# A change to a kernel

A Trainium2 kernel in raw Bass. Each change is traced through the code before it is run; then its result is given, and at the end why.

## The inputs

From the reference program:

~~~python
D_MODEL = 1024
BATCH = 1
SEQ = 512
DEPTH = 2
GRID_W = 64
Q_BLOCK = 128
N_BRANCHES = 4
BRANCH_WIDTH = 256
A_Q_HEADS = 4
A_KV_HEADS = 2
A_HEAD_DIM = 64
ROPE_THETA = 10000.0
SSM_HEADS = 4
SSM_HEAD_DIM = 64
SSM_GROUPS = 2
SSM_STATE = 128
SSM_CONV = 5
SSM_CHUNK = 128
DIFF_HEADS = 4
DIFF_QK_DIM = 32
DIFF_V_DIM = 64
REL_BUCKETS = 32
REL_MAX_DIST = 128
SGU_GROUPS = 4
SGU_GROUP_DIM = 64
SGU_CHUNK = 128
N_EXPERTS = 16
EC_CAPACITY = 2
D_FF_EXPERT = 1024
PLE_DIM = 256
EPS = 1e-6
IN_SIZES = (
    A_Q_HEADS * A_HEAD_DIM, A_KV_HEADS * A_HEAD_DIM, A_KV_HEADS * A_HEAD_DIM,
    SSM_HEADS * SSM_HEAD_DIM, SSM_HEADS * SSM_HEAD_DIM,
    SSM_GROUPS * SSM_STATE, SSM_GROUPS * SSM_STATE, SSM_HEADS, SSM_HEADS,
    DIFF_HEADS * 2 * DIFF_QK_DIM, DIFF_HEADS * 2 * DIFF_QK_DIM, DIFF_HEADS * DIFF_V_DIM,
    2 * SGU_GROUPS * SGU_GROUP_DIM,
)
IN_WIDTH = sum(IN_SIZES)
CONV_CH = SSM_HEADS * SSM_HEAD_DIM + 2 * SSM_GROUPS * SSM_STATE
N_MIXERS = 2
def setup_inputs(seed=0):
    out = dict(first_inputs(seed))
    for name, value in second_inputs(seed + 1).items():
        if name != "x":
            out[name + "_2"] = value
    return out
def setup_inputs(seed=0):
    import zlib
    import numpy as np
    out = dict(_drawn_inputs(seed))
    spreads = {}
    factors = {'g_qnorm': 6.839, 'g_knorm': 6.635, 'd_skip': 2.954, 'g_ple': 3.607, 'ffn_conv_b_2': 2.77}
    for name, (base, spread) in spreads.items():
        noise = np.random.default_rng([zlib.crc32(name.encode()), seed]).standard_normal(out[name].shape)
        drawn = base * np.exp(spread * noise) if base else spread * noise
        out[name] = __import__('jax').numpy.asarray(drawn.astype(out[name].dtype))
    for name, factor in factors.items():
        out[name] = (out[name] * factor).astype(out[name].dtype)
    return out
~~~

## The kernel

This version passes the check below. Parts that the changes do not touch are left out, as marked.

~~~python
import math
from contextlib import ExitStack
import concourse.bass as bass
import numpy as np
from concourse import mybir
F32 = mybir.dt.float32
F32R = mybir.dt.float32r
ALU = mybir.AluOpType
ACT = mybir.ActivationFunctionType
AXX = mybir.AxisListType.X
P = 128
S = 512
D = 1024
TB = S // P
KT = D // P
EPS = 1e-6
DEPTH = 2
NEG = -1.0e30
CQ, CKV, CZ, CX, CB, CC, CDT = 0, 256, 512, 768, 1024, 1280, 1536
CDQ, CDK, CDV, CU, CV = 1544, 1800, 2056, 2312, 2568
# ... lines 21 to 27 stand in the diff
NCOL = _n
COLS2 = {}
_n = 0
# ... lines 31 to 35 left out
class Signal:
# ... lines 37 to 40 left out
    def inc(self):
        self.made += 1
        return self.sem, 1
    def dma(self):
        self.made += 16
        return self.sem, 16
    def ge(self, n):
        return self.sem, self.base + n
    def own(self):
        return self.sem, self.made
class Order:
    def __init__(self, eng, done):
        self.eng, self.done = eng, done
    def __call__(self, ins):
        ins.then_inc(*self.done.inc())
        self.eng.wait_ge(self.done.sem, self.done.made)
class Signals:
# ... lines 58 to 63 left out
    def stage_end(self):
        for s in self.all.values():
            s.base = s.made
# ... lines 67 to 69 left out
            def _(sp):
                for s in self.all.values():
                    sp.sem_clear(s.sem)
# ... lines 73 to 79 left out
    sig = v.sig
# ... lines 81 to 93 left out
def norm_stage(v, g_cols, xs, ahead=None, sync=None, pool=None, small=None):
    nc, sig = v.nc, v.sig
    scaled, turned, hi_done, lo_done = sig("rows_scaled"), sig("norm_turned"), sig("norm_hi"), sig("norm_lo")
    with nc.Block() as block:
        @block.sync
        def _(sp):
            if sync:
                sync(sp)
            if ahead:
                ahead.first_loads(sp)
# ... lines 104 to 133 left out
        def _(pe):
            for kt in range(KT):
                for tb in range(TB):
                    if kt == 0:
                        pe.wait_ge(*scaled.ge(tb + 1))
                    last = pe.transpose(v.ps[kt][:, tb * P:(tb + 1) * P], xs(tb)[:, kt * P:(kt + 1) * P], v.ident[:])
                last.then_inc(*turned.inc())
    sig.stage_end()
class Tile:
    def __init__(self, srcs, groups, needs=None, pre_act=None, pre_dve=None):
        self.srcs, self.groups, self.needs, self.pre_act, self.pre_dve = srcs, groups, needs, pre_act, pre_dve
        self.elems = max(at + int(np.prod(s.shape[1:])) for at, s in srcs)
# ... lines 146 to 152 left out
        nc, sig = v.nc, v.sig
# ... lines 154 to 171 left out
    def ge(self, s, n):
        return s.sem, self.start[s] + n
    def load(self, sp, n):
        for at, src in self.tiles[n].srcs:
# ... lines 176 to 199 left out
        nc, sig = v.nc, v.sig
# ... lines 201 to 212 left out
            def _(sp):
                for n in range(self.loads_before, len(tiles)):
                    if n >= RAW:
                        sp.wait_ge(*self.ge(self.lo_made, n - RAW + 1))
                    self.load(sp, n)
# ... lines 218 to 277 left out
def w_rows(w, c0, n, k0=0, kt=KT):
    return w[k0:k0 + kt * P, c0:c0 + n].rearrange("(k p) c -> p k c", p=P)
def features_out(v, col, cols, act=None, dve=None):
    return Group([((kt * cols + col, P), h_slices(v, kt)) for kt in range(KT)], S, act, dve)
def tokens_out(v, tb, cols, n, act=None, dve=None):
# ... lines 283 to 297 left out
    def __init__(self, scores, keys, value, row, qb, bias=None, close=None, bank=0, closes=False):
        self.scores, self.keys, self.value, self.row, self.qb, self.bias, self.bank, self.closes = scores, keys, value, row, qb, bias, bank, closes
def attention_stage(v, units, n_soft, take_out, scale2=None, head_rows=None, before=None):
    nc, sig = v.nc, v.sig
    N = len(units)
# ... lines 303 to 305 left out
        def sb(name, shape):
            return ctx.enter_context(nc.sbuf_tensor(v.name(name), shape, F32))
# ... lines 308 to 317 left out
        scored, maxed, exped, normed, turned, copied, pv_done, out_taken = (
            sig("scores_ready"), sig("max_ready"), sig("exp_ready"), sig("probs_ready"), sig("probs_turned"),
            sig("turned_copied"), sig("pv_done"), sig("heads_taken"))
        row_sum, row_sb = sig("head_row_sum"), sig("head_row_ready")
        per_head = TB
        block = ctx.enter_context(nc.Block())
# ... lines 324 to 431 left out
def feature_norm_stage(v, jobs, ahead=None):
    nc, sig = v.nc, v.sig
    ctx = ExitStack()
    with ctx:
        def sb(name):
            return ctx.enter_context(nc.sbuf_tensor(v.name(name), [P, S], F32))
        nb = max(len(j[0]) for j in jobs)
        N, RS = len(jobs), 8
# ... lines 440 to 443 left out
        block = ctx.enter_context(nc.Block())
# ... lines 445 to 483 left out
        def _(pe):
            for n, (ins, outs, gains, extra, ones, width) in enumerate(jobs):
                pe.wait_ge(*squared.ge(counts[n + 1]))
                for i in range(len(ins)):
                    last = pe.matmul(v.ps[n % 8][:], ones, sq[n % 2][i][:], start=(i == 0), stop=(i == len(ins) - 1))
                last.then_inc(*summed.inc())
        @block.vector
        def _(dve):
# ... lines 492 to 499 left out
            for n, (ins, outs, gains, extra, ones, width) in enumerate(jobs):
                dve.wait_ge(*rstd.ge(n + 1))
                for i, (a, o) in enumerate(zip(ins, outs)):
                    dst = buffer(n, i) if isinstance(o, tuple) else o
                    if extra is None:
                        dve.scalar_tensor_tensor(out=dst, in0=a, scalar=gains[i], in1=rs[n % RS][:], op0=ALU.mult, op1=ALU.mult).then_inc(*out_f.inc())
                    else:
                        order(dve.scalar_tensor_tensor(out=dst, in0=a, scalar=gains[i], in1=rs[n % RS][:], op0=ALU.mult, op1=ALU.mult))
                        dve.tensor_tensor(dst, dst, extra[i], ALU.mult).then_inc(*out_f.inc())
# ... lines 509 to 514 left out
def split_stage(v, jobs, ahead=None):
    nc, sig = v.nc, v.sig
    hi_done, lo_done = sig("split_hi"), sig("split_lo")
    with nc.Block() as block:
# ... lines 519 to 521 left out
        def _(act):
            for src, hi, lo in jobs:
                act.activation(hi, src, ACT.Copy).then_inc(*hi_done.inc())
            if ahead:
                ahead.first_high(act)
        @block.vector
        def _(dve):
            for n, (src, hi, lo) in enumerate(jobs):
                dve.wait_ge(*hi_done.ge(n + 1))
                dve.tensor_tensor(lo, src, hi.bitcast(F32), ALU.subtract).then_inc(*lo_done.inc())
            if ahead:
                ahead.first_rest(dve)
    sig.stage_end()
class SmallValues:
    def __init__(self, v):
        self.v = v
        self.cols_loaded, self.prods, self.exps = v.sig("cols_loaded"), v.sig("lambda_sums"), v.sig("lambda_exps")
    def load(self, sp):
        sp.dma_start(self.v.cols[:], self.v.io["cols"][self.v.layer, :, :].rearrange("a p c -> p (a c)")).then_inc(*self.cols_loaded.dma())
    def act(self, act):
        v, c, prods, exps = self.v, self.v.col, self.prods, self.exps
# ... lines 543 to 549 stand in the diff
        dve.wait_ge(*self.cols_loaded.ge(16))
        lv = c("lam_vec")
        for i in range(2):
            order(dve.tensor_tensor(v.lam_tmp[:], lv[:, i * 64:i * 64 + 32], lv[:, i * 64 + 32:i * 64 + 64], ALU.mult))
            dve.tensor_reduce(v.small[:, i:i + 1], v.lam_tmp[:], AXX, ALU.add).then_inc(*prods.inc())
            dve.wait_ge(*prods.ge(i + 1))
        dve.tensor_scalar(v.gq[:], c("g_q"), 64.0 ** -0.5, None, ALU.mult)
        dve.tensor_scalar(v.gdiff[:], c("g_diff"), c("lam_init")[:, 1:2], None, ALU.mult)
    def dve_lambda(self, dve):
        v, c = self.v, self.v.col
        order = Order(dve, v.sig("dve_order"))
        dve.wait_ge(*self.exps.ge(3))
        order(dve.tensor_tensor(v.small[:, 4:5], v.small[:, 3:4], v.small[:, 2:3], ALU.subtract))
        order(dve.tensor_tensor(v.neg_lam[:], v.small[:, 4:5], c("lam_init")[:, 0:1], ALU.subtract))
def ssm_stage(v, conv, dt_rows, z, y_hi_lo):
    nc, sig = v.nc, v.sig
    xh, bt, ct = conv[0:2], conv[2:4], conv[4:6]
    c = v.col
    ctx = ExitStack()
# ... lines 569 to 708 stand in the diff
    with ctx:
        def sb(name, shape, dt=F32):
            return ctx.enter_context(nc.sbuf_tensor(v.name(name), shape, dt))
# ... lines 712 to 720 left out
        loaded, turned, copied, mixed, biased, hi_done = (sig("sgu_loaded"), sig("sgu_turned"), sig("sgu_copied"), sig("sgu_mixed"), sig("sgu_biased"), sig("sgu_hi"))
        tables, swapped, roped = sig("rope_tables_loaded"), sig("rope_swapped"), sig("rope_done")
        with nc.Block() as block:
            @block.sync
            def _(sp):
                sp.dma_start(cos[:], v.io["c_cos"]).then_inc(*tables.dma())
                sp.dma_start(sin[:], v.io["c_sin"]).then_inc(*tables.dma())
                sp.dma_start(ws[:], v.io["w_spatial_t"][layer, :, :, :].rearrange("a p g t -> p (a g) t")).then_inc(*loaded.dma())
                sp.dma_start(bs[:], v.io["b_spatial_r"][layer, :, :, :].rearrange("a p g t -> p (a g) t")).then_inc(*loaded.dma())
            @block.tensor
            def _(pe):
                for i in range(2):
                    for b in range(TB):
                        last = pe.transpose(v.ps[i][:, b * P:(b + 1) * P], vn[i][:, b * P:(b + 1) * P], v.ident[:])
                    last.then_inc(*turned.inc())
# ... lines 736 to 758 left out
            def _(pool):
                for h in range(4):
                    r = (1 - h % 2) * 64
                    pool.memset(k_pad[h][r:r + 64, :], 0.0)
# ... lines 763 to 781 left out
def relative_bias_stage(v):
    nc, sig = v.nc, v.sig
    W = 1024
    scratch = nc.dram_tensor("rel_scratch", [4, P * W], F32, kind="Internal").ap()
    ctx = ExitStack()
    with ctx:
# ... lines 788 to 791 left out
        with nc.Block() as block:
            @block.sync
            def _(sp):
# ... lines 795 to 802 left out
                for h in range(4):
                    src = scratch[h:h + 1, 127:127 + P * (W - 1)].rearrange("a (p w) -> p (a w)", w=W - 1)[:, 0:896]
# ... lines 805 to 808 left out
            def _(pe):
                pe.wait_ge(*tables.ge(32))
                for h in range(4):
                    for c in range(2):
                        pe.matmul(v.ps[2 * h + c][:], table[:, h, :], onehot[:, c * S:(c + 1) * S], start=True, stop=True).then_inc(*made.inc())
            @block.scalar
            def _(act):
                for i in range(8):
                    act.wait_ge(*made.ge(i + 1))
                    act.activation(wide[:, i // 2, (i % 2) * S:(i % 2 + 1) * S], v.ps[i][:], ACT.Copy).then_inc(*copied.inc())
            @block.vector
            def _(dve):
                dve.memset(v.eps[:], EPS)
                dve.memset(v.ones_row[:], 1.0)
    sig.stage_end()
def mixer(v):
    nc, sig, layer = v.nc, v.sig, v.layer
    w_in = v.io["w_in"][layer, :, :].rearrange("a k n -> (a k) n")
    c = v.col
    outer = ExitStack()
    with outer:
# ... lines 830 to 834 left out
        with ExitStack():
            def sb(scope, name, shape, dt=F32):
                return scopes[scope].enter_context(nc.sbuf_tensor(v.name(name), shape, dt))
            z = sb("b", "z", [P, 2, S])
            xbc = sb("b", "xbc", [P, 6, S + 4])
            dt_rows = sb("b", "dt_rows", [8, S])
# ... lines 841 to 865 left out
            tiles = [
                Tile([(0, w_rows(w_in, CQ, 256))], [features_out(v, b * P, 256, copy_to(q[:, b, :])) for b in range(2)]),
                Tile([(0, w_rows(w_in, CKV, 256))], [features_out(v, 0, 256, copy_to(k[:]))] + [
                    Group([(h_slices(v, kt, tb * P, P), (kt * 256 + P, P)) for kt in range(KT)], P, copy_to(val[:, tb, :])) for tb in range(TB)]),
                Tile([(0, w_rows(w_in, CZ, 256))], [features_out(v, b * P, 256, silu_to(z[:, b, :])) for b in range(2)]),
            ] + [
# ... lines 872 to 878 stand in the diff
                Tile([(0, w_rows(w_in, CU, 256))], [features_out(v, b * P, 256, gelu_to(uv[:, b, :])) for b in range(2)]),
                Tile([(0, w_rows(w_in, CV, 256))], [features_out(v, b * P, 256, gelu_to(uv[:, 2 + b, :])) for b in range(2)]),
            ]
            with ExitStack() as p_ctx:
# ... lines 883 to 885 left out
                def convolve(i):
                    def pre(dve):
                        dve.wait_ge(*took.ge(2 * i + 2))
                        for b in range(2):
# ... lines 890 to 893 left out
                            for j in range(1, 5):
                                ins = dve.scalar_tensor_tensor(out=acc, in0=xbc[:, k, j:j + S], scalar=cw[:, 5 * k + j:5 * k + j + 1], in1=acc, op0=ALU.mult, op1=ALU.add)
                                if j < 4:
                                    v.order(ins)
                            ins.then_inc(*conv_done.inc())
# ... lines 899 to 913 left out
            k_pad = [scopes["d"].enter_context(nc.sbuf_tensor(v.name(f"k_pad{h}"), [P, S], F32)) for h in range(4)]
            sgu_rope_stage(v, [uv[:, i, :] for i in range(4)], layer, branch(3), q, k[:], k_pad)
            with ExitStack() as c_ctx:
                o = c_ctx.enter_context(nc.sbuf_tensor(v.name("o_c"), [P, 2, S], F32))
                units = [Unit([[(dq[:, h // 2, qb * P:(qb + 1) * P], dk_pad[:, h // 2, (h % 2) * 2 + j, :], 0, S)] for j in range(2)], S,
                              lambda kb, h=h: dval[:, kb, h * 64:(h + 1) * 64], (h % 2) * 64, qb,
                              bias=v.rel[:, h, 384 - qb * P:384 - qb * P + S], closes=(h % 2 == 1 and qb == TB - 1))
# ... lines 921 to 923 left out
            with ExitStack() as a_ctx:
                o = a_ctx.enter_context(nc.sbuf_tensor(v.name("o_a"), [P, 2, S], F32))
                units = [Unit([[(q[:, h // 2, qb * P:(qb + 1) * P], k_pad[h][:], 0, S)]], S,
# ... lines 927 to 935 left out
        with ExitStack() as m_ctx:
            m_hi = m_ctx.enter_context(nc.sbuf_tensor(v.name("merged_hi"), [P, KT, S], F32R))
            m_lo = m_ctx.enter_context(nc.sbuf_tensor(v.name("merged_lo"), [P, KT, S], F32R))
            with ExitStack() as g_ctx:
                gate = [g_ctx.enter_context(nc.sbuf_tensor(v.name(f"gate{i}"), [P, S], F32)) for i in range(5)]
                acc = [g_ctx.enter_context(nc.sbuf_tensor(v.name(f"macc{i}"), [P, S], F32)) for i in range(2)]
# ... lines 942 to 966 left out
def moe(v):
    nc, sig, layer = v.nc, v.sig, v.layer
    NE, CAP = 16, 64
# ... lines 970 to 973 left out
        def sb(name, shape, dt=F32):
            return ctx.enter_context(nc.sbuf_tensor(v.name(name), shape, dt))
# ... lines 976 to 992 left out
        def tmp(name, shape, dt=F32):
# ... lines 994 to 1001 left out
        loaded, split_hi, split_lo, logits, nmax, exped, normed, turned, t_copied, slots, slots_turned = (
            sig("router_loaded"), sig("router_hi"), sig("router_lo"), sig("router_logits"), sig("router_max"), sig("router_exp"),
            sig("affinity_ready"), sig("affinity_turned"), sig("affinity_t_copied"), sig("slots_ready"), sig("slots_turned"))
# ... lines 1005 to 1206 left out
            def _(dve):
                vector_pick(dve, 0)
                vector_weight(dve, 0)
                vector_pair(dve, 0, False)
                with dve.Fori(1, NP - 1) as i:
                    vector_pair(dve, i, False)
                vector_pair(dve, NP - 1, True)
            @block.scalar
            def _(act):
                scalar_pick_rows(act, 0)
                scalar_pick_scatter(act, 0)
                scalar_pair(act, 0, False)
                with act.Fori(1, NP - 1) as i:
                    scalar_pair(act, i, False)
                scalar_pair(act, NP - 1, True)
# ... lines 1222 to 1233 left out
    nc, sig, layer = v.nc, v.sig, v.layer
# ... lines 1235 to 1270 left out
    nc, sig = v.nc, v.sig
# ... lines 1272 to 1277 left out
        def sb(name, dt=F32):
            return ctx.enter_context(nc.sbuf_tensor(v.name(name), [P, S], dt))
# ... lines 1280 to 1283 left out
        silued, y_done, hi_done, lo_done = sig("ffn_silu"), sig("ffn_product"), sig("ffn_hi"), sig("ffn_lo")
# ... lines 1285 to 1330 left out
        order = []
# ... lines 1332 to 1338 left out
        for kind, s in order:
# ... lines 1340 to 1348 left out
        for n, (kind, s) in enumerate(order):
# ... lines 1350 to 1355 left out
    nc, sig = v.nc, v.sig
# ... lines 1357 to 1362 left out
            def sb(name, shape, dt=F32):
                return ctx.enter_context(nc.sbuf_tensor(v.name(name), shape, dt))
# ... lines 1365 to 1405 left out
                def _(act):
                    act.wait_ge(*d_sig.ge(1))
                    act.activation(t[1][:], t[1][:], ACT.Exp, scale=-1.0).then_inc(*a_sig.inc())
                    act.wait_ge(*a_sig.ge(1))
                    act.activation(t[2][:], t[1][:], ACT.Ln, bias=v.ones_row[0:H, 0:1]).then_inc(*a_sig.inc())
# ... lines 1411 to 1423 left out
    nc, sig = v.nc, v.sig
# ... lines 1425 to 1432 left out
            def sb(name, shape, dt=F32):
                return ctx.enter_context(nc.sbuf_tensor(v.name(name), shape, dt))
# ... lines 1435 to 1439 left out
                def _(act):
                    act.wait_ge(*lbs.ge(1))
                    act.activation(lb[:, 0, :], lb[:, 0, :], ACT.Exp).then_inc(*exps.inc())
                    act.activation(lb[:, 1, :], lb[:, 1, :], ACT.Exp).then_inc(*exps.inc())
# ... lines 1444 to 1634 left out
def gained_norm_stage(v, gains, dst, store=False, loads=()):
    nc, sig = v.nc, v.sig
    with ExitStack() as ctx:
# ... lines 1638 to 1640 left out
        with nc.Block() as block:
            @block.sync
            def _(sp):
# ... lines 1644 to 1648 left out
                if store:
                    for tb in range(TB):
                        sp.wait_ge(*ready.ge(tb + 1))
                        sp.dma_start(v.out[tb * P:(tb + 1) * P, :], dst[:, tb, :]).then_inc(*stored.dma())
                    sp.wait_ge(*stored.ge(16 * TB))
            @block.scalar
            def _(act):
                mean_square_roots(v, lambda tb: xs[:, tb, :], act=act)
            @block.vector
            def _(dve):
                mean_square_roots(v, lambda tb: xs[:, tb, :], dve=dve)
                dve.wait_ge(*loaded.ge(16))
                for tb in range(TB):
                    dve.scalar_tensor_tensor(out=dst[:, tb, :], in0=v.x[:, tb, :], scalar=v.rstd[:, tb:tb + 1], in1=g[:],
                                             op0=ALU.mult, op1=ALU.mult).then_inc(*ready.inc())
    sig.stage_end()
def program(nc, io, out, parts="mefhg"):
    v = Env()
    v.nc, v.io, v.out = nc, io, out
# ... lines 1668 to 1673 left out
    with ctx:
        v.sig = Signals(nc, ctx)
        def sb(n, shape, dt=F32):
            return ctx.enter_context(nc.sbuf_tensor(n, shape, dt))
        v.ps = [ctx.enter_context(nc.psum_tensor(f"bank{i}", [P, S], F32)) for i in range(8)]
        v.x = sb("x", [P, TB, D])
        v.h_hi, v.h_lo = sb("h_hi", [P, KT, S], F32R), sb("h_lo", [P, KT, S], F32R)
        v.ident, v.blk64, v.ones, v.rot, v.mask = (sb(n, [P, P]) for n in ("identity", "ones_by_64", "ones", "rope_swap", "causal_mask"))
        v.tri = sb("triangles", [P, 2, P])
        v.iota64, v.ones_row, v.eps = sb("iota64", [P, 64]), sb("ones_row", [P, S]), sb("eps", [P, 1])
        v.ssq, v.rms, v.rstd = sb("sum_squares", [P, TB]), sb("rms", [P, TB]), sb("rstd", [P, TB])
        v.const_loads = [(v.x[:], io["x"].rearrange("(b p) d -> p b d", p=P))] + [(t[:], io[n]) for t, n in (
            (v.ident, "c_ident"), (v.blk64, "c_blk64"), (v.ones, "c_ones"), (v.rot, "c_rot"), (v.mask, "c_mask"), (v.tri, "c_tri"),
            (v.iota64, "c_iota64"))]
        first = ExitStack()
        with first:
            def sb1(n, shape):
# ... lines 1691 to 1697 stand in the diff
            with nc.Fori(0, DEPTH) as layer:
                v.layer, v.layer_at = bass.ds(layer, 1), layer
                v.small_values = SmallValues(v)
# ... lines 1701 to 1703 left out
                        def _(sp):
                            v.small_values.load(sp)
                            sp.wait_ge(*v.small_values.cols_loaded.ge(16))
# ... lines 1707 to 1714 left out
        v.cols = sb("cols_second", [P, NCOL2])
# ... lines 1716 to 1727 left out
def shape_constants():
    i = np.arange(P)
    t = np.arange(S)
    f32 = np.float32
# ... lines 1732 to 1737 stand in the diff
    rot = np.zeros((P, P))
    for base in range(0, P, 32):
        for j in range(16):
# ... lines 1741 to 1754 left out
def laid_out(inp):
    f32 = np.float32
    L = DEPTH
    io = {}
    for n in ("w_in", "w_branch", "w_branch_gate", "w_out", "w_router", "w_exp_gate", "w_exp_up", "w_exp_down", "w_ple_gate", "w_ple",
              "att_w_in_2", "att_w_out_2", "hgrn_w_in_2", "hgrn_w_out_2", "ffn_w_up_2", "ffn_w_down_2"):
        io[n] = inp[n]
# ... lines 1762 to 1771 left out
    cols = np.zeros((L, P, NCOL), f32)
    def put(n, a):
        at, wd = COLS[n]
        cols[:, :a.shape[1], at:at + wd] = a
# ... lines 1776 to 1778 left out
    put("g_q", np.tile(inp["g_qnorm"], (1, 2))[:, :, None])
    put("g_k", np.tile(inp["g_knorm"], (1, 2))[:, :, None])
    put("conv_w", np.transpose(inp["conv_w"].reshape(L, 5, 6, P), (0, 3, 2, 1)).reshape(L, P, 30))
    put("conv_b", by_block(inp["conv_b"]))
    put("d_skip", by_block(np.repeat(inp["d_skip"], 64, axis=1)))
    put("g_ssm", by_block(inp["g_ssm"]))
# ... lines 1785 to 1791 stand in the diff
    put("lam_init", np.repeat(np.stack([init, 1.0 - init], 1)[:, None, :].astype(f32), P, axis=1))
    io["cols"] = cols
    cols2 = np.zeros((P, NCOL2), f32)
    def put2(n, a):
        at, wd = COLS2[n]
# ... lines 1797 to 1808 left out
def kernel(**inputs):
# ... lines 1810 to 1813 left out
    io = {n: nc.dram_tensor(f"in_{n}", a.shape, mybir.dt.from_np(a.dtype), kind="ExternalInput").ap() for n, a in data.items()}
# ... lines 1815 to 1818 left out
~~~

## The check

Each version is built for the chip and then run in the instruction-level simulator with its race detector on. The run must end, and the outputs must be finite and agree with the reference within bounds. A version can fail by a data race, a semaphore race, a deadlock, NaN or inf, wrong values, a read of memory that it has not written, or a refusal by the build. The simulator fills memory that was never written with NaN and refuses most reads of bytes that still belong to an earlier tile.

## Change 1, to the kernel above

~~~diff
--- before.py
+++ after.py
@@ -21,7 +21,7 @@
 COLS = {}
 _n = 0
 for _name, _w in (("g_mix", 8), ("g_moe", 8), ("g_ple", 8), ("g_q", 1), ("g_k", 1), ("conv_w", 30), ("conv_b", 6),
-                  ("d_skip", 2), ("g_ssm", 2), ("g_diff", 1), ("g_sgu", 2), ("dt_bias", 1), ("a_log", 1),
+                  ("d_skip", 2), ("g_ssm", 2), ("g_diff", 1), ("g_sgu", 2), ("dt_bias", 1), ("a_log", 8),
                   ("lam_vec", 128), ("lam_init", 2)):
     COLS[_name] = (_n, _w)
     _n += _w
@@ -543,7 +543,7 @@
         act.wait_ge(*prods.ge(2))
         act.activation(v.small[:, 2:3], v.small[:, 0:1], ACT.Exp).then_inc(*exps.inc())
         act.activation(v.small[:, 3:4], v.small[:, 1:2], ACT.Exp).then_inc(*exps.inc())
-        act.activation(v.expa[0:8, :], c("a_log")[0:8, :], ACT.Exp).then_inc(*exps.inc())
+        act.activation(v.expa[:], c("a_log"), ACT.Exp).then_inc(*exps.inc())
     def dve_sums(self, dve):
         v, c, prods = self.v, self.v.col, self.prods
         order = Order(dve, v.sig("dve_order"))
@@ -569,140 +569,237 @@
     with ctx:
         def sb(name, shape, dt=F32):
             return ctx.enter_context(nc.sbuf_tensor(v.name(name), shape, dt))
-        dt = sb("dt", [P, S])
-        dta = sb("dta", [P, S])
-        tmp = [sb(f"dt_tmp{i}", [8, S]) for i in range(3)]
-        sums = [[sb(f"sums{d}{b}", [P, S]) for b in range(TB)] for d in range(2)]
-        cols = sb("sum_cols", [P, 3, TB, 8])
-        x_tok = sb("x_tok", [P, TB, 256])
-        gt = [[sb(f"gt{g}{b}", [P, S]) for b in range(TB)] for g in range(2)]
-        prepared = sig("ssm_rows_zeroed")
+        u, e1, l1, r1, dt, dta = (sb(n, [P, TB, 8]) for n in ("dt_raw", "dt_exp", "dt_log", "dt_rest", "dt", "dta"))
+        decays = sb("ssm_decays", [P, 64])
+        to_end = [decays[:, 16 * d:16 * d + 16].rearrange("p (b h) -> p b h", b=TB) for d in range(2)]
+        chunk_decay = decays[:, 32:64]
+        x_tok, b_tok = sb("x_tok", [P, TB, 256]), sb("b_tok", [P, TB, 256])
+        x_dt, x_end = [[sb(f"{n}{d}", [P, TB, 256]) for d in range(2)] for n in ("x_dt", "x_end")]
+        gm = [[sb(f"g_masked{g}{d}", [P, S]) for d in range(2)] for g in range(2)]
+        NL, NE, NW = 3, 3, 3
+        steps_in = [sb(f"decay_steps{i}", [P, TB, P]) for i in range(NL)]
+        decay = [sb(f"decay{i}", [P, S]) for i in range(NE)]
+        wgt = [sb(f"weights{i}", [P, S]) for i in range(NW)]
+        from_start = [sb(f"from_start{j}", [P, S]) for j in range(4)]
+        prev = [sb(f"prev_state{j}", [P, 3, P]) for j in range(4)]
+        off = [sb(f"y_off{j}", [P, S]) for j in range(4)]
+        y = [sb(f"y{g}", [P, S]) for g in range(2)]
+        strict = sb("strict_triangles", [P, 2, P])
+        dt_turned, dt_sig, act_sig, dta_ok = sig("dt_turned"), sig("ssm_dve"), sig("ssm_act"), sig("dta_ready")
+        x_turned, b_turned, x_copied, b_copied = sig("ssm_x_turned"), sig("ssm_b_turned"), sig("ssm_x_copied"), sig("ssm_b_copied")
+        g_done, g_masked, sums_done, decays_ok, x_dt_ok, x_end_ok = (
+            sig("ssm_g"), sig("ssm_g_masked"), sig("decay_sums"), sig("decays_ready"), sig("x_dt_ready"), sig("x_end_ready"))
+        steps_ok, rows_done, rows_exp, w_ok, y_done = sig("decay_steps_ready"), sig("decay_rows"), sig("decay_exp"), sig("weights_ready"), sig("y_summed")
+        s_done, s_ok, off_done, off_ok = sig("states_summed"), sig("states_ready"), sig("y_off_summed"), sig("y_off_ready")
+        items = [(j, kind) for j in range(4) for kind in (0, 1, 2)]
+        N = len(items)
+        items_of_unit = [t for t in range(N) if items[t][1] < 2]
+        def units_before(t):
+            return sum(kind < 2 for _, kind in items[:t])
+        def chunks(d):
+            return (0, 1, 2) if d == 0 else (3, 2, 1)
+        def rows_bank(t):
+            return v.ps[1 + t % 2]
+        strict_loaded = sig("strict_loaded")
         with nc.Block() as block:
-            dt_sig, act_sig, turned, taken, g_done = sig("ssm_dve"), sig("ssm_act"), sig("ssm_turned"), sig("ssm_taken"), sig("ssm_g")
+            @block.sync
+            def _(sp):
+                sp.dma_start(strict[:], v.io["c_strict"]).then_inc(*strict_loaded.dma())
             @block.gpsimd
             def _(pool):
-                for a in [dt] + sums[0] + sums[1]:
-                    pool.memset(a[:], 0.0).then_inc(*prepared.inc())
+                pool.wait_ge(*strict_loaded.ge(16))
+                pool.wait_ge(*dta_ok.ge(1))
+                for t, (j, kind) in enumerate(items):
+                    if kind < 2:
+                        n, d, h = units_before(t), j % 2, 2 * (j // 2) + kind
+                        if n >= NL:
+                            pool.wait_ge(*rows_done.ge(items_of_unit[n - NL] + 1))
+                        pool.tensor_tensor(steps_in[n % NL][:], strict[:, d:d + 1, :].to_broadcast([P, TB, P]),
+                                           dta[:, :, 4 * d + h:4 * d + h + 1].to_broadcast([P, TB, P]), ALU.mult).then_inc(*steps_ok.inc())
             @block.vector
             def _(dve):
                 order = Order(dve, sig("dve_order"))
-                t0, t1, t2 = tmp[0][:], tmp[1][:], tmp[2][:]
-                order(dve.tensor_scalar(t0, dt_rows, c("dt_bias")[0:8, :], None, ALU.add))
-                dve.scalar_tensor_tensor(out=t1, in0=t0, scalar=-1.0, in1=t0, op0=ALU.mult, op1=ALU.max).then_inc(*dt_sig.inc())
+                dve.wait_ge(*dt_turned.ge(1))
+                order(dve.tensor_copy(u[:], v.ps[0][:, 0:32].rearrange("p (b c) -> p b c", b=TB)))
+                dve.scalar_tensor_tensor(out=r1[:], in0=u[:], scalar=-1.0, in1=u[:], op0=ALU.mult, op1=ALU.max).then_inc(*dt_sig.inc())
                 dve.wait_ge(*act_sig.ge(1))
-                dve.tensor_scalar(t2, t1, 1.0, None, ALU.add).then_inc(*dt_sig.inc())
+                dve.tensor_scalar(r1[:], e1[:], 1.0, None, ALU.add).then_inc(*dt_sig.inc())
                 dve.wait_ge(*act_sig.ge(2))
-                order(dve.tensor_scalar(t2, t2, 1.0, 1e-30, ALU.subtract, ALU.max))
-                order(dve.reciprocal(t2, t2))
-                order(dve.tensor_tensor(t2, t2, t1, ALU.mult))
-                order(dve.tensor_tensor(t2, t2, dta[0:8, :], ALU.mult))
-                order(dve.tensor_scalar(t0, t0, 0.0, None, ALU.max))
-                dve.wait_ge(*prepared.ge(9))
-                order(dve.tensor_tensor(dt[0:8, :], t0, t2, ALU.add))
-                order(dve.tensor_scalar(dta[0:8, :], dt[0:8, :], v.expa[0:8, :], -1.0, ALU.mult, ALU.mult))
-                for b in range(TB):
-                    lo, hi = b * P, (b + 1) * P
-                    dve.tensor_tensor_scan(sums[0][b][0:8, lo:S], dta[0:8, lo:S], v.ones_row[0:8, lo:S], 0.0, ALU.add, ALU.mult).then_inc(*dt_sig.inc())
-                    rev = slice(hi - 1, None, -1)
-                    dve.tensor_tensor_scan(sums[1][b][0:8, rev], dta[0:8, rev], v.ones_row[0:8, 0:hi], 0.0, ALU.add, ALU.mult).then_inc(*dt_sig.inc())
-                dve.wait_ge(*turned.ge(1))
-                dve.tensor_scalar(cols[:, 0:2, :, :], v.ps[0][:, 0:64].rearrange("p (a b c) -> p a b c", a=2, b=TB), -1.0, None, ALU.mult)
-                dve.tensor_copy(cols[:, 2, :, :], v.ps[0][:, 64:96].rearrange("p (b c) -> p b c", b=TB))
+                order(dve.tensor_scalar(r1[:], r1[:], 1.0, 1e-30, ALU.subtract, ALU.max))
+                order(dve.reciprocal(r1[:], r1[:]))
+                order(dve.tensor_tensor(r1[:], r1[:], e1[:], ALU.mult))
+                order(dve.tensor_tensor(r1[:], r1[:], l1[:], ALU.mult))
+                order(dve.tensor_scalar(u[:], u[:], 0.0, None, ALU.max))
+                order(dve.tensor_tensor(dt[:], u[:], r1[:], ALU.add))
+                dve.scalar_tensor_tensor(out=dta[:], in0=dt[:], scalar=-1.0, in1=v.expa[:].unsqueeze(1).to_broadcast([P, TB, 8]),
+                                         op0=ALU.mult, op1=ALU.mult).then_inc(*dta_ok.inc())
+                dve.wait_ge(*x_copied.ge(2))
+                for d in range(2):
+                    dve.tensor_tensor(x_dt[d][:].rearrange("p b (h q) -> p b h q", h=4), x_tok[:].rearrange("p b (h q) -> p b h q", h=4),
+                                      dt[:, :, 4 * d:4 * d + 4].unsqueeze(3).to_broadcast([P, TB, 4, 64]), ALU.mult).then_inc(*x_dt_ok.inc())
+                for g in range(2):
+                    for d in range(2):
+                        dve.wait_ge(*g_done.ge(g + 1))
+                        dve.tensor_tensor(gm[g][d][:].rearrange("p (b l) -> p b l", b=TB), v.ps[3 + g][:].rearrange("p (b l) -> p b l", b=TB),
+                                          v.tri[:, d:d + 1, :].to_broadcast([P, TB, P]), ALU.mult).then_inc(*g_masked.inc())
+                dve.wait_ge(*decays_ok.ge(1))
+                dve.wait_ge(*x_dt_ok.ge(2))
+                for d in range(2):
+                    dve.tensor_tensor(x_end[d][:].rearrange("p b (h q) -> p b h q", h=4), x_dt[d][:].rearrange("p b (h q) -> p b h q", h=4),
+                                      to_end[d].unsqueeze(3).to_broadcast([P, TB, 4, 64]), ALU.mult).then_inc(*x_end_ok.inc())
+                dve.wait_ge(*g_masked.ge(4))
+                def weigh(t):
+                    j, kind = items[t]
+                    n = units_before(t)
+                    dve.wait_ge(*rows_exp.ge(t + 1))
+                    if n >= NW:
+                        dve.wait_ge(*y_done.ge(n - NW + 1))
+                    dve.tensor_tensor(wgt[n % NW][:], decay[n % NE][:], gm[j // 2][j % 2][:], ALU.mult).then_inc(*w_ok.inc())
+                def carry(j):
+                    g, d = divmod(j, 2)
+                    dve.wait_ge(*s_done.ge(j + 1))
+                    src = v.ps[5 + j % 2]
+                    order(dve.tensor_copy(prev[j][:, 0, :], src[:, 0:P]))
+                    for m in (1, 2):
+                        for hh in range(2):
+                            at = chunks(d)[m] * 8 + 4 * d + 2 * g + hh
+                            q = slice(hh * 64, hh * 64 + 64)
+                            ins = dve.scalar_tensor_tensor(out=prev[j][:, m, q], in0=prev[j][:, m - 1, q], scalar=chunk_decay[:, at:at + 1],
+                                                           in1=src[:, m * P + hh * 64:m * P + hh * 64 + 64], op0=ALU.mult, op1=ALU.add)
+                            if m == 1 or hh == 0:
+                                order(ins)
+                    ins.then_inc(*s_ok.inc())
+                def take_off(j):
+                    d = j % 2
+                    lo, hi = (P, S) if d == 0 else (0, S - P)
+                    dve.wait_ge(*off_done.ge(j + 1))
+                    dve.wait_ge(*rows_exp.ge(3 * j + 3))
+                    dve.tensor_tensor(off[j][:, lo:hi], v.ps[7 - 7 * (j % 2)][:, lo:hi], from_start[j][:, lo:hi], ALU.mult).then_inc(*off_ok.inc())
+                def finish(g):
+                    dve.wait_ge(*y_done.ge(4 * g + 4))
+                    order(dve.scalar_tensor_tensor(out=y[g][:], in0=xh[g], scalar=c("d_skip")[:, g:g + 1], in1=v.ps[3 + g][:], op0=ALU.mult, op1=ALU.add))
+                    dve.wait_ge(*off_ok.ge(2 * g + 2))
+                    order(dve.tensor_tensor(y[g][:, P:S], y[g][:, P:S], off[2 * g][:, P:S], ALU.add))
+                    order(dve.tensor_tensor(y[g][:, 0:S - P], y[g][:, 0:S - P], off[2 * g + 1][:, 0:S - P], ALU.add))
+                    order(dve.tensor_tensor(y[g][:], y[g][:], z[g], ALU.mult))
+                for j in range(4):
+                    weigh(3 * j)
+                    weigh(3 * j + 1)
+                    carry(j)
+                    if j >= 1:
+                        take_off(j - 1)
+                    if j == 3:
+                        finish(0)
+                take_off(3)
+                finish(1)
             @block.scalar
             def _(act):
+                for i in range(2):
+                    act.wait_ge(*x_turned.ge(i + 1))
+                    act.activation(x_tok[:, :, i * P:(i + 1) * P], v.ps[1 + i][:].rearrange("p (b c) -> p b c", b=TB), ACT.Copy).then_inc(*x_copied.inc())
                 act.wait_ge(*dt_sig.ge(1))
-                act.activation(tmp[1][:], tmp[1][:], ACT.Exp, scale=-1.0).then_inc(*act_sig.inc())
+                act.activation(e1[:], r1[:], ACT.Exp, scale=-1.0).then_inc(*act_sig.inc())
                 act.wait_ge(*dt_sig.ge(2))
-                act.activation(dta[0:8, :], tmp[2][:], ACT.Ln).then_inc(*act_sig.inc())
-                for i in range(2):
-                    act.wait_ge(*g_done.ge(i + 1))
-                    act.activation(x_tok[:, :, i * P:(i + 1) * P], v.ps[1 + i][:].rearrange("p (b c) -> p b c", b=TB), ACT.Copy)
+                act.activation(l1[:], r1[:], ACT.Ln).then_inc(*act_sig.inc())
                 for g in range(2):
-                    for b in range(TB):
-                        k = g * TB + b
-                        act.wait_ge(*g_done.ge(3 + k))
-                        act.activation(gt[g][b][:], v.ps[3 + k % 4][:], ACT.Copy).then_inc(*taken.inc())
+                    act.wait_ge(*b_turned.ge(g + 1))
+                    act.activation(b_tok[:, :, g * P:(g + 1) * P], v.ps[5 + g][:].rearrange("p (b c) -> p b c", b=TB), ACT.Copy).then_inc(*b_copied.inc())
+                act.wait_ge(*sums_done.ge(1))
+                act.activation(decays[:], v.ps[0][:, 32:96], ACT.Exp).then_inc(*decays_ok.inc())
+                for t, (j, kind) in enumerate(items):
+                    act.wait_ge(*rows_done.ge(t + 1))
+                    n = units_before(t)
+                    if kind < 2 and n >= NE:
+                        act.wait_ge(*w_ok.ge(n - NE + 1))
+                    dst = decay[n % NE] if kind < 2 else from_start[j]
+                    act.activation(dst[:], rows_bank(t)[:], ACT.Exp).then_inc(*rows_exp.inc())
             @block.tensor
             def _(pe):
+                for b in range(TB):
+                    last = pe.transpose(v.ps[0][:, b * 8:b * 8 + 8], dt_rows[:, b * P:(b + 1) * P], v.ident[0:8, 0:8])
+                last.then_inc(*dt_turned.inc())
                 for i in range(2):
                     for b in range(TB):
                         last = pe.transpose(v.ps[1 + i][:, b * P:(b + 1) * P], xh[i][:, b * P:(b + 1) * P], v.ident[:])
+                    last.then_inc(*x_turned.inc())
+                for g in range(2):
+                    for b in range(TB):
+                        last = pe.matmul(v.ps[3 + g][:, b * P:(b + 1) * P], bt[g][:, b * P:(b + 1) * P], ct[g][:, b * P:(b + 1) * P], start=True, stop=True)
                     last.then_inc(*g_done.inc())
                 for g in range(2):
                     for b in range(TB):
-                        k = g * TB + b
-                        if k >= 4:
-                            pe.wait_ge(*taken.ge(k - 3))
-                        pe.matmul(v.ps[3 + k % 4][:], bt[g][:, b * P:(b + 1) * P], ct[g], start=True, stop=True).then_inc(*g_done.inc())
-                pe.wait_ge(*dt_sig.ge(2 + 2 * TB))
-                for b in range(TB):
-                    for a, src in enumerate((sums[0][b], sums[1][b], dt)):
-                        last = pe.matmul(v.ps[0][:, (a * TB + b) * 8:(a * TB + b) * 8 + 8], src[:, b * P:(b + 1) * P], v.ident[:, 0:8], start=True, stop=True)
-                last.then_inc(*turned.inc())
+                        last = pe.transpose(v.ps[5 + g][:, b * P:(b + 1) * P], bt[g][:, b * P:(b + 1) * P], v.ident[:])
+                    last.then_inc(*b_turned.inc())
+                pe.wait_ge(*dta_ok.ge(1))
+                pe.wait_ge(*strict_loaded.ge(16))
+                for d in range(2):
+                    pe.matmul(v.ps[0][:, 32 + 16 * d:48 + 16 * d], strict[:, d, :], dta[:, :, 4 * d:4 * d + 4], start=True, stop=True)
+                pe.matmul(v.ps[0][:, 64:96], v.ones[:], dta[:], start=True, stop=True).then_inc(*sums_done.inc())
+                def rows(t):
+                    j, kind = items[t]
+                    g, d = divmod(j, 2)
+                    if t < 2:
+                        pe.wait_ge(*x_copied.ge(2))
+                    else:
+                        pe.wait_ge(*rows_exp.ge(t - 1))
+                    n = units_before(t)
+                    if kind < 2:
+                        pe.wait_ge(*steps_ok.ge(n + 1))
+                    for b in range(TB):
+                        out = rows_bank(t)[:, b * P:(b + 1) * P]
+                        if kind < 2:
+                            last = pe.matmul(out, steps_in[n % NL][:, b, :], v.tri[:, d, :], start=True, stop=True)
+                        else:
+                            for hh in range(2):
+                                at = 4 * d + 2 * g + hh
+                                last = pe.matmul(out[hh * 64:hh * 64 + 64, :], dta[:, b, at:at + 1].to_broadcast([P, 64]), v.tri[:, d, :], start=True, stop=True)
+                    last.then_inc(*rows_done.inc())
+                def products(t):
+                    j, kind = items[t]
+                    g, d = divmod(j, 2)
+                    n, h = units_before(t), 2 * g + kind
+                    pe.wait_ge(*w_ok.ge(n + 1))
+                    if n == 0:
+                        pe.wait_ge(*g_masked.ge(4))
+                        pe.wait_ge(*x_dt_ok.ge(2))
+                    for b in range(TB):
+                        last = pe.matmul(v.ps[3 + g][kind * 64:kind * 64 + 64, b * P:(b + 1) * P], x_dt[d][:, b, h * 64:(h + 1) * 64],
+                                         wgt[n % NW][:, b * P:(b + 1) * P], start=(d == 0 and b == 0), stop=(d == 1 and b == TB - 1))
+                    last.then_inc(*y_done.inc())
+                def states(j):
+                    g, d = divmod(j, 2)
+                    if j == 0:
+                        pe.wait_ge(*b_copied.ge(2))
+                    if d == j:
+                        pe.wait_ge(*x_end_ok.ge(d + 1))
+                    if j >= 2:
+                        pe.wait_ge(*s_ok.ge(j - 1))
+                    for m, b in enumerate(chunks(d)):
+                        last = pe.matmul(v.ps[5 + j % 2][:, m * P:(m + 1) * P], b_tok[:, b, g * P:(g + 1) * P], x_end[d][:, b, g * P:(g + 1) * P], start=True, stop=True)
+                    last.then_inc(*s_done.inc())
+                def from_states(j):
+                    g, d = divmod(j, 2)
+                    pe.wait_ge(*s_ok.ge(j + 1))
+                    if j == 1:
+                        pe.wait_ge(*decays_ok.ge(1))
+                    if j >= 2:
+                        pe.wait_ge(*off_ok.ge(j - 1))
+                    for m, b in enumerate(chunks(d)):
+                        to = b + 1 - 2 * d
+                        last = pe.matmul(v.ps[7 - 7 * (j % 2)][:, to * P:(to + 1) * P], prev[j][:, m, :], ct[g][:, to * P:(to + 1) * P], start=True, stop=True)
+                    last.then_inc(*off_done.inc())
+                for t in range(N + 3):
+                    if t < N:
+                        rows(t)
+                    if t < N and items[t][1] == 1:
+                        states(items[t][0])
+                    if t >= 2 and t - 2 < N and items[t - 2][1] < 2:
+                        products(t - 2)
+                    if t >= 4 and t % 3 == 1:
+                        from_states(t // 3 - 1)
+                from_states(3)
         sig.stage_end()
-        NA, NW = 4, 3
-        arg = [sb(f"decay{i}", [P, S]) for i in range(NA)]
-        wgt = [sb(f"weights{i}", [P, S]) for i in range(NW)]
-        r_ps = [v.ps[0], v.ps[1], v.ps[4]]
-        units = [(h, b, d) for h in range(4) for b in range(TB) for d in range(2)]
-        rows_done, arg_done, exp_done, masked, w_done, y_done = (
-            sig("decay_rows"), sig("decay_args"), sig("decay_exp"), sig("decay_masked"), sig("weights_ready"), sig("y_summed"))
-        with nc.Block() as block:
-            def span(b, d):
-                return (b * P, S) if d == 0 else (0, (b + 1) * P)
-            @block.tensor
-            def _(pe):
-                for i in range(len(units) + 3):
-                    if i < len(units):
-                        h, b, d = units[i]
-                        lo, hi = span(b, d)
-                        if i >= len(r_ps):
-                            pe.wait_ge(*arg_done.ge(i - len(r_ps) + 1))
-                        pe.matmul(r_ps[i % 3][:, lo:hi], v.ident[:, d * 4 + h:d * 4 + h + 1].to_broadcast([P, P]), sums[d][b][:, lo:hi], start=True, stop=True).then_inc(*rows_done.inc())
-                    if i >= 3:
-                        h, b, d = units[i - 3]
-                        lo, hi = span(b, d)
-                        pe.wait_ge(*w_done.ge(i - 2))
-                        pe.matmul(v.ps[2 + h // 2][(h % 2) * 64:(h % 2) * 64 + 64, lo:hi], x_tok[:, b, h * 64:(h + 1) * 64], wgt[(i - 3) % NW][:, lo:hi],
-                                  start=(b == 0 and d == 0), stop=(b == TB - 1 and d == 1)).then_inc(*y_done.inc())
-            @block.vector
-            def _(dve):
-                order = Order(dve, sig("dve_order"))
-                for i in range(len(units) + 2):
-                    if i < len(units):
-                        h, b, d = units[i]
-                        lo, hi = span(b, d)
-                        dve.wait_ge(*rows_done.ge(i + 1))
-                        if i >= NA:
-                            dve.wait_ge(*w_done.ge(i - NA + 1))
-                        dve.tensor_scalar(arg[i % NA][:, lo:hi], r_ps[i % 3][:, lo:hi], cols[:, d, b, d * 4 + h:d * 4 + h + 1], 0.0, ALU.add, ALU.min).then_inc(*arg_done.inc())
-                    if i >= 2:
-                        t = i - 2
-                        h, b, d = units[t]
-                        lo, hi = span(b, d)
-                        dve.wait_ge(*exp_done.ge(t + 1))
-                        a = arg[t % NA]
-                        order(dve.tensor_tensor(a[:, b * P:(b + 1) * P], a[:, b * P:(b + 1) * P], v.tri[:, d, :], ALU.mult))
-                        if t >= NW:
-                            dve.wait_ge(*y_done.ge(t - NW + 1))
-                        dve.scalar_tensor_tensor(out=wgt[t % NW][:, lo:hi], in0=a[:, lo:hi], scalar=cols[:, 2, b, d * 4 + h:d * 4 + h + 1],
-                                                 in1=gt[h // 2][b][:, lo:hi], op0=ALU.mult, op1=ALU.mult).then_inc(*w_done.inc())
-            @block.scalar
-            def _(act):
-                for i, (h, b, d) in enumerate(units):
-                    lo, hi = span(b, d)
-                    act.wait_ge(*arg_done.ge(i + 1))
-                    act.activation(arg[i % NA][:, lo:hi], arg[i % NA][:, lo:hi], ACT.Exp).then_inc(*exp_done.inc())
-        sig.stage_end()
-        with nc.Block() as block:
-            @block.vector
-            def _(dve):
-                order = Order(dve, sig("dve_order"))
-                for i in range(2):
-                    order(dve.scalar_tensor_tensor(out=wgt[i][:], in0=xh[i], scalar=c("d_skip")[:, i:i + 1], in1=v.ps[2 + i][:], op0=ALU.mult, op1=ALU.add))
-                    order(dve.tensor_tensor(wgt[i][:], wgt[i][:], z[i], ALU.mult))
-        sig.stage_end()
-        feature_norm_stage(v, [([wgt[0][:], wgt[1][:]], y_hi_lo, [c("g_ssm")[:, i:i + 1] for i in range(2)], None, v.ones[:], 256)])
+        feature_norm_stage(v, [([y[0][:], y[1][:]], y_hi_lo, [c("g_ssm")[:, i:i + 1] for i in range(2)], None, v.ones[:], 256)])
 def sgu_rope_stage(v, u_v, layer, o_hi_lo, q, k, k_pad):
     nc, sig = v.nc, v.sig
     ctx = ExitStack()
@@ -872,7 +969,7 @@
                 Tile([(0, w_rows(w_in, c0, 256))], [features_out(v, b * P, 256, None, dcopy_to(xbc[:, 2 * i + b, 2:S + 2])) for b in range(2)])
                 for i, c0 in enumerate((CX, CB, CC))
             ] + [
-                Tile([(0, w_rows(w_in, CDT, P))], [features_out(v, 0, P, lambda act, ps: act.activation(dt_rows[:], ps[0:8, :], ACT.Copy))]),
+                Tile([(0, w_rows(w_in, CDT, P))], [features_out(v, 0, P, lambda act, ps: act.activation(dt_rows[:], ps[0:8, :], ACT.Identity, bias=c("dt_bias")[0:8, :]))]),
                 Tile([(0, w_rows(w_in, CDQ, 256))], [features_out(v, b * P, 256, scaled_query(b)) for b in range(2)]),
                 Tile([(0, w_rows(w_in, CDK, 256))], [features_out(v, b * P, 256, padded_keys(b)) for b in range(2)]),
                 Tile([(0, w_rows(w_in, CDV, 256))], [tokens_out(v, tb, 256, 256, copy_to(dval[:, tb, :])) for tb in range(TB)]),
@@ -1691,7 +1788,7 @@
                 return first.enter_context(nc.sbuf_tensor(n, shape, F32))
             v.rel, v.cols = sb1("rel_bias", [P, 4, 896]), sb1("cols", [P, NCOL])
             v.lam_tmp, v.small, v.neg_lam, v.gq, v.gdiff, v.expa = (sb1("lam_tmp", [P, 32]), sb1("small", [P, 8]), sb1("neg_lam", [P, 1]),
-                                                                   sb1("gq", [P, 1]), sb1("gdiff", [P, 1]), sb1("exp_a", [P, 1]))
+                                                                   sb1("gq", [P, 1]), sb1("gdiff", [P, 1]), sb1("exp_a", [P, 8]))
             relative_bias_stage(v)
             v.col = lambda n: v.cols[:, COLS[n][0]:COLS[n][0] + COLS[n][1]]
             v.sig.clear()
@@ -1732,6 +1829,7 @@
     out = {"c_ident": np.eye(P), "c_blk64": (i[:, None] // 64 == i[None, :] // 64), "c_ones": np.ones((P, P)),
            "c_mask": np.where(i[None, :] > i[:, None], NEG, 0.0),
            "c_tri": np.stack([i[None, :] >= i[:, None], i[None, :] <= i[:, None]], 1),
+           "c_strict": np.stack([i[None, :] < i[:, None], i[None, :] > i[:, None]], 1),
            "c_chunk_tri": (i[None, :] >= i[:, None]) & (i[:, None] // 64 == i[None, :] // 64),
            "c_chunk_mask": np.broadcast_to(t % 64 != 0, (P, S)),
            "c_iota64": np.broadcast_to(np.arange(64), (P, 64))}
@@ -1785,7 +1883,7 @@
     put("g_diff", np.tile(inp["g_diff"], (1, 2))[:, :, None])
     put("g_sgu", by_block(inp["g_sgu"]))
     put("dt_bias", np.concatenate([inp["dt_bias_f"], inp["dt_bias_b"]], 1)[:, :, None])
-    put("a_log", np.concatenate([inp["a_log_f"], inp["a_log_b"]], 1)[:, :, None])
+    put("a_log", np.repeat(np.concatenate([inp["a_log_f"], inp["a_log_b"]], 1)[:, None, :], P, axis=1))
     lam = np.concatenate([inp[f"lambda_{n}"] for n in ("q1", "k1", "q2", "k2")], 1)
     put("lam_vec", np.repeat(lam[:, None, :], P, axis=1))
     init = np.array([0.8 - 0.6 * math.exp(-0.3 * i) for i in range(L)])
~~~

### Trace

1. Hunks in order.
- `a_log` widens from 1 to 8 columns in `COLS`, and `expa` becomes `[P, 8]`. `put("a_log", ...)` fills all 128 partitions, and the ACT `Exp` covers the whole tile.
- `ssm_stage` is rewritten. It has new tiles `u..dta`, `decays`, `b_tok`, `x_dt`, `x_end`, `gm`, `steps_in`, `decay`, `wgt`, `from_start`, `prev`, `off`, `y` and `strict`. All eight PSUM banks are used, and there are about 25 signals, in one block.
- `feature_norm_stage` now takes `y[0]`, `y[1]`.
- The `dt_rows` copy becomes `Identity` with bias `dt_bias`.
- `c_strict` is a new constant input.

2. `a_log` and `expa`. `put` writes `[L, 128, 8]` into a width of 8, and `COLS` is addressed by name, so the later offsets shift together. Broadcast over chunks, `expa[:].unsqueeze(1)` gives `[P, 4, 8]`, which matches `dta`. The bias `c("dt_bias")[0:8, :]` is `[8, 1]`. The columns are loaded in the layer loop, and `dve_sums` begins with `dve.wait_ge(*self.cols_loaded.ge(16))`. Closed.

3. dt arithmetic. `u` comes from the transposes in ps[0][:, 0:32]. `r1` is |u|, `e1 = exp(-|u|)`, `r1 = 1 + e1` and `l1 = ln(r1)`. Then `r1` becomes (1/(r1-1))·e1·l1 and `dt = max(u, 0) + r1`. This is the old formula. Each in-place step is wrapped in `order(...)`, and the ACT exchanges are guarded by `dt_sig` 1, 2 and `act_sig` 1, 2. Closed.

4. Decay algebra. For d=0, `strict[k, m]` is 1 for m<k and `tri[k, l]` is 1 for l>=k. The rows matmul therefore gives the sum over m<k<=l, which is the segment decay. For d=1 it gives l<=k<m. `gm` masks the other triangle. `to_end` uses `strict[:, d]` against `dta`, the sum after m. `chunk_decay` column `chunk*8 + 4d + 2g + hh` matches ps[0] columns 64:96. `from_start` sums `dta` through `tri`, inclusive. `to = b + 1 - 2 * d` gives 1,2,3 and 2,1,0, which are the column ranges that `take_off` reads. The values agree.

5. Operand forms. `to_broadcast` on POOL reads only SBUF. The matmul moving operand `dta[:, :, 4 * d:4 * d + 4]` is `[P, 4, 4]` against an output of `[P, 16]`; the element counts agree, and whether the builder asks for equal ranks is not printed. No 32-bit PSUM rule is broken.

6. PSUM accumulation in ps[3+g]. The matmul with `start=(d == 0 and b == 0)` writes only columns 0:128. Do b=1..3 add to stale G values? The Trainium skill's PSUM page says that the first matmul clears the written bits of the whole bank on its quadrants, so b=1..3 overwrite. `kind` 0 and 1 lie in different quadrants. At d=1 the bits are set and the products add. PE waits for `g_masked.ge(4)` before the first product, so the G values have been read. Closed.

7. Rows and buffers. Banks ps[1], ps[2]: t=0,1 wait for `x_copied` 2, and t=5 waits for `rows_exp` 4, so item 3 (same bank) has been read. `steps_in` at n=3 waits for `rows_done` of item 1. `decay` at n=3 waits for `w_ok` 1, and `wgt` at n=3 waits for `y_done` 1. At n=7 these are rows_done 8, w_ok 5 and y_done 5. All match slot n-3.

8. States. ps[5], ps[6]: j=0 waits for `b_copied` 2, j=2 for `s_ok` 1 and j=3 for `s_ok` 2. `if d == j` takes x_end_ok 1 at j=0 and 2 at j=1. In `carry`, the last instruction alone is not ordered, and it carries `s_ok`. Closed.

9. Deadlock. PE at t=4 runs rows(4), states(1), from_states(0), which needs `s_ok` 1; carry(0) follows weigh(0), weigh(1), which need rows_exp 2. At t=5, products(3) needs w_ok 3, from weigh(3), which needs rows_exp 4. At t=7, from_states(1) needs s_ok 2 after weigh(4), which needs y_done 1. At t=8, products(6) needs w_ok 5, behind take_off(0) (off_done 1, rows_exp 3). At t=10, from_states(2) needs s_ok 3 and off_ok 1. At t=11, products(9) needs w_ok 7, behind take_off(1) (off_done 2, rows_exp 6). No cycle appears.

10. How many times is `from_states` called? `N = 12`, and the loop is `for t in range(N + 3)`, so t = 0..14. The condition `if t >= 4 and t % 3 == 1` holds at t = 4, 7, 10 and 13, with `t // 3 - 1` = 0, 1, 2 and 3. So t=13 already issues `from_states(3)`. The line after the loop, `from_states(3)`, issues it a second time.

11. What orders the second call? Its waits are `s_ok.ge(4)` and `off_ok.ge(2)`. Both were met by the first call, so it adds no ordering. It writes `v.ps[7 - 7 * 1]`, which is ps[0], at columns 256:384, 128:256 and 0:128, and raises `off_done` to 5. On the vector queue, `take_off(3)` waits for `off_done.ge(4)`, met by the first call, and then reads `v.ps[0][:, 0:384]`. The second set of PE writes needs `off_ok.ge(4)` to come after that read, or the read needs `off_done.ge(5)`; neither line exists. The PE write and DVE read overlap in the same bytes, bank and quadrants. The PSUM page calls a TensorE write beside a VectorE read of one bank and quadrant a collision, even with identical values. No later wait separates them: t=14 holds no work for PE, since `items[12]` is beyond N.

12. Do earlier ps[0] uses also clash? The transposes are read before `dta_ok`, and the sums are read before `decays_ok`, which j=1 waits for. j=3's first call waits for off_ok 2. Only the repeat is open.

13. `finish`. `y_done` 4 and 8 match the four units per group, and `off_ok` 2 and 4 match `take_off`. PE is writing ps[4] while ps[3] is read. Closed.

14. Space. The new SSM tiles take about 78 KiB against about 60 KiB before. The mixer's other tiles are partly left out, so the total cannot be formed.

15. Weighing. The duplicated `from_states(3)` leaves a PE write of ps[0] unordered with `take_off(3)`'s read on every schedule. The values would be the same, so wrong numbers are not the expected form. A refusal for space or for the matmul operand rank is possible but unsupported by printed lines. The forecast is a data race on bank 0.

Verdict before the run: it fails with a data race (chance of passing: 9 in 100).

### Result

The version failed with a data race.

~~~text
PsumBankConflict: PSUM bank conflict (core 0): DVE READ(bank0) and the earlier PE WRITE(bank0) both use PSUM bank 0, partitions 0-31, and nothing orders them: the earlier instruction is PE instruction #1204 and engine DVE is only synchronized with PE instructions through #1201.
Prior Instruction I-2992 :  PE Matmult out=[dt.float32@bank0_set:[[512, 128], [1, 128]]] in=[dt.float32@xbc_1_set+2582:[[3096, 128], [1, 128]], dt.float32@prev_state3_1_set+256:[[384, 128], [1, 128]]] start_tensor_calc=True stop_tensor_calc=True tile_size=(128, 128) tile_position=(0, 0)  update:S[y_off_summed]++1
Current Instruction I-2735 : DVE TensorTensor wait:S[decay_exp]>=12 out=[dt.float32@y_off3_1_set:[[512, 128], [1, 384]]] in=[dt.float32@bank0_set:[[512, 128], [1, 384]], dt.float32@from_start3_1_set:[[512, 128], [1, 384]]] op=AluOpType.mult  update:S[y_off_ready]++1
~~~

## Trying a fix

Step 11 found it. The bank0 write is PE #1204, the repeated `from_states(3)`'s last matmul (prev_state3+256, m=2, columns 0:128). `take_off(3)`'s read has `off_done.ge(4)`, so DVE is synchronized only through #1201, three matmuls earlier: the first call's end.

~~~diff
--- before.py
+++ after.py
@@ -798,5 +798,4 @@
                     if t >= 4 and t % 3 == 1:
                         from_states(t // 3 - 1)
-                from_states(3)
         sig.stage_end()
         feature_norm_stage(v, [([y[0][:], y[1][:]], y_hi_lo, [c("g_ssm")[:, i:i + 1] for i in range(2)], None, v.ones[:], 256)])
~~~

The loop still issues `from_states` for 0, 1, 2 and 3 at t = 4, 7, 10 and 13, so `off_done` ends at 4, the count `take_off(3)` awaits, and PE writes bank 0 no more in the stage. No awaited count, tile or value changes. The build got through, so space and operand forms are less doubtful. What remains is a fault in lines left out, or in a later part that this stop hid. Chance of passing: 88 in 100.

The patched version passed the check.

The run confirms that the repeated call was the fault; the patched version was not run on a chip. The patch cures it: `take_off(3)` now waits for the last `off_done` increment of the stage. It gives up no overlap and no part of the change, since the loop already makes all four calls. Ending the loop at `range(N + 1)` and keeping the call after it would issue the same four calls; that form was not run. The run bears out the forecast.

## Why change 1 failed

The Trainium skill's PSUM page gives the rule: a TensorE write and a VectorE read must not use one bank and quadrant at once. The rule goes by bank and quadrant, so a write that repeats the same values falls under it, and a colliding read mostly gets wrong data. A chip is therefore exposed whenever the two overlap (not run).

Before the change, each reuse of a bank in `r_ps` waited for `arg_done` of the unit that had last used it.

The trace in hindsight. The forecast before the first run was right. Steps 10 and 11 decided it, by counting the calls and then testing the waits of the repeat.

Step 7 is false in "At n=7 these are rows_done 8": `items_of_unit[4]` is 6, so the wait is for 7. Its "`rows_done` of item 1" at n=3 is item 0, count 1. Step 4 gives "the sum after m" without regard to direction, which holds only for d=0: with d=1, `strict` keeps k<m, the sum before m. Neither touches the verdict.

Steps 5 and 14 left operand rank and space open; the failing version built and the patched version passed, which settles both. No second fault showed.

To carry over. When a software-pipelined loop is followed by a drain call, list the trips on which the loop makes that call. If the drain repeats one, check whether its waits are already met and whether the consumer waits only for the first completion.
